# A change to a kernel

A Trainium2 kernel in Tile. Each change is traced through the code before it is run; then its result is given, and at the end why.

## The inputs

From the reference program:

~~~python
D_MODEL = 1024
BATCH = 1
SEQ = 1024
DEPTH = 1
SB_HEADS = 8
SB_HEAD_DIM = 64
SB_WIDTH = SB_HEADS * SB_HEAD_DIM
SB_BLOCK = 128
GLA_HEADS = 4
GLA_DK = 64
GLA_DV = 128
GLA_KW = GLA_HEADS * GLA_DK
GLA_VW = GLA_HEADS * GLA_DV
GLA_RANK = 16
GLA_TAU = 16.0
GLA_CHUNK = 64
D_FF = 2816
CONV_WIDTH = 3
EPS = 1e-6
IN_SIZES = (SB_WIDTH, SB_WIDTH, SB_WIDTH,
            GLA_KW, GLA_KW, GLA_VW, GLA_VW,
            GLA_RANK,
            D_MODEL, D_MODEL)
IN_TOTAL = sum(IN_SIZES)
kernel_name = "hybrid_stickbreak_gla_convffn"
_drawn_inputs = setup_inputs
def setup_inputs(seed: int = 0) -> dict:
    key = jax.random.key(seed)
    ks = jax.random.split(key, 16)
    f32 = jnp.float32
    def nrm(k, shape, scale):
        return jax.random.normal(k, shape, f32) * scale
    return {
        "x": jax.random.normal(ks[0], (BATCH, SEQ, D_MODEL), f32),
        "norm_mix_g": 1.0 + nrm(ks[1], (DEPTH, D_MODEL), 0.02),
        "w_in": nrm(ks[2], (DEPTH, D_MODEL, IN_TOTAL), D_MODEL ** -0.5),
        "b_gate": nrm(ks[3], (DEPTH, 2, D_MODEL), 0.02),
        "w_alpha_up": nrm(ks[4], (DEPTH, GLA_RANK, GLA_KW), GLA_RANK ** -0.5),
        "b_alpha": nrm(ks[5], (DEPTH, GLA_KW), 0.1),
        "gla_norm_g": 1.0 + nrm(ks[6], (DEPTH, GLA_VW), 0.02),
        "w_branch_sb": nrm(ks[7], (DEPTH, SB_WIDTH, D_MODEL), SB_WIDTH ** -0.5),
        "w_branch_gla": nrm(ks[8], (DEPTH, GLA_VW, D_MODEL), GLA_VW ** -0.5),
        "w_out": nrm(ks[9], (DEPTH, D_MODEL, D_MODEL), D_MODEL ** -0.5),
        "norm_ffn_g": 1.0 + nrm(ks[10], (DEPTH, D_MODEL), 0.02),
        "w_ffn_in": nrm(ks[11], (DEPTH, D_MODEL, 2 * D_FF), D_MODEL ** -0.5),
        "conv_w": nrm(ks[12], (DEPTH, CONV_WIDTH, D_FF), CONV_WIDTH ** -0.5),
        "conv_b": nrm(ks[13], (DEPTH, D_FF), 0.01),
        "w_ffn_out": nrm(ks[14], (DEPTH, D_FF, D_MODEL), D_FF ** -0.5),
        "norm_final_g": 1.0 + nrm(ks[15], (D_MODEL,), 0.02),
    }
def setup_inputs(seed=0):
    import zlib
    import numpy as np
    out = dict(_drawn_inputs(seed))
    spreads = {}
    factors = {'norm_mix_g': 3.195,
     'b_gate': 8.0,
     'b_alpha': 3.611,
     'gla_norm_g': 8.0,
     'norm_ffn_g': 11.425,
     'conv_b': 31.669,
     'norm_final_g': 8.188}
    for name, (base, spread) in spreads.items():
        noise = np.random.default_rng([zlib.crc32(name.encode()), seed]).standard_normal(out[name].shape)
        drawn = base * np.exp(spread * noise) if base else spread * noise
        out[name] = __import__('jax').numpy.asarray(drawn.astype(out[name].dtype))
    for name, factor in factors.items():
        out[name] = (out[name] * factor).astype(out[name].dtype)
    return out
~~~

## The kernel

This version passes the check below. Parts that the changes do not touch are left out, as marked.

~~~python
from contextlib import ExitStack
import concourse.bass as bass
import concourse.tile as tile
from concourse import mybir
from concourse.masks import make_identity
from concourse._compat import with_exitstack
F32 = mybir.dt.float32
F32R = mybir.dt.float32r
AF = mybir.ActivationFunctionType
ALU = mybir.AluOpType
PSUM = bass.MemoryType.PSUM
DRAM = bass.MemoryType.DRAM
P = 128
D = 1024
S = 1024
NT = S // P
NK = D // P
HALF = 512
SBH, SBD = 8, 64
GH, GK, GV = 4, 64, 128
RANK = 16
DFF = 2816
NF = DFF // P
EPS = 1e-6
TAU = 16.0
C_SQ, C_SK, C_SV = 0, 512, 1024
C_GQ, C_GK, C_GV, C_GR, C_GA = 1536, 1792, 2048, 2560, 3072
C_GATE = 3088
GROUPS = [(f, min(3, NF - f)) for f in range(0, NF, 3)]
@with_exitstack
def block_kernel(ctx: ExitStack, tc: tile.TileContext, x, norm_mix_g, w_in, b_gate, w_alpha_up, b_alpha,
                 gla_norm_g, w_branch_sb, w_branch_gla, w_out, norm_ffn_g, w_ffn_in, conv_w, conv_b,
                 w_ffn_out, norm_final_g, out):
    nc = tc.nc
    x, out = x[0], out[0]
    w_in, w_alpha_up, w_out = w_in[0], w_alpha_up[0], w_out[0]
    w_branch_sb, w_branch_gla = w_branch_sb[0], w_branch_gla[0]
    w_ffn_in, w_ffn_out = w_ffn_in[0], w_ffn_out[0]
    uid = [0]
    def nm(s):
# ... lines 41 to 48 stand in the diff
    def mul(o, a, b):
        nc.vector.tensor_tensor(out=o, in0=a, in1=b, op=ALU.mult)
    def add(o, a, b):
        nc.vector.tensor_tensor(out=o, in0=a, in1=b, op=ALU.add)
    def split(h, l, src):
        nc.scalar.copy(h, src)
        sub(l, src, h.bitcast(F32))
    ident = cp.tile([P, P], F32, tag="ident", name="ident")
    make_identity(nc, ident)
    ones = cp.tile([P, P], F32, tag="ones", name="ones")
    nc.gpsimd.memset(ones, 1.0)
    eps = cp.tile([P, 1], F32, tag="eps", name="eps")
    nc.gpsimd.memset(eps, EPS)
    def wslab(src, view, shape):
        raw = wp.tile([P, 1024], F32, tag="wraw", name=nm("wraw"))
        nc.sync.dma_start(raw.rearrange(view, **shape), src)
        h = wp.tile([P, 1024], F32R, tag="wh", name=nm("wh"))
        l = wp.tile([P, 1024], F32R, tag="wl", name=nm("wl"))
        split(h, l, raw)
        return h.rearrange(view, **shape), l.rearrange(view, **shape)
    def wcols(w, c0, nk=NK):
        c = 1024 // nk
        return wslab(w[:, c0:c0 + c].rearrange("(k p) c -> p k c", p=P), "p (k c) -> p k c", dict(k=nk))
    def wrows(w, k0, c0):
        return wslab(w[k0 * P:(k0 + 2) * P, c0:c0 + 512].rearrange("(k p) c -> p k c", p=P),
                     "p (k c) -> p k c", dict(k=2))
    vecs = [(b_gate.rearrange("a b (k p) -> (a b k) p", p=P), 16),
            (b_alpha.rearrange("a (k p) -> (a k) p", p=P), 2),
            (gla_norm_g.rearrange("a (k p) -> (a k) p", p=P), 4),
            (conv_w.rearrange("a b (k p) -> (a b k) p", p=P), 3 * NF),
            (conv_b.rearrange("a (k p) -> (a k) p", p=P), NF)]
    NV = sum(n for _, n in vecs)
    V_BG, V_BA, V_GG, V_CW, V_CB = 0, 16, 18, 22, 22 + 3 * NF
# ... lines 82 to 89 stand in the diff
        ss = pool.tile([P, 1], F32, tag="ss", name=nm("ss"), bufs=2)
        nc.scalar.activation(dst, src, AF.Square, accum_out=ss)
        rs = pool.tile([P, 1], F32, tag="rs", name=nm("rs"), bufs=2)
        nc.scalar.activation(rs, ss, AF.Sqrt, bias=eps, scale=1.0 / D)
        ri = pool.tile([P, 1], F32, tag="ri", name=nm("ri"), bufs=2)
        nc.vector.reciprocal(ri, rs)
        nc.vector.scalar_tensor_tensor(out=dst, in0=src, scalar=ri, in1=g, op0=ALU.mult, op1=ALU.mult)
    def turn(src, i, dh, dl):
        for q in range(2):
            pt = bank(*TR)
            for k in range(4):
                nc.tensor.transpose(pt[:, k * P:(k + 1) * P], src[:, (4 * q + k) * P:(4 * q + k + 1) * P], ident)
            pv = pt.rearrange("p (k c) -> p k c", k=4)
            h = dh[:, 4 * q:4 * q + 4, i * P:(i + 1) * P]
            nc.scalar.copy(h, pv)
            sub(dl[:, 4 * q:4 * q + 4, i * P:(i + 1) * P], pv, h.bitcast(F32))
    def fm(wh, wl, rh, rl, nk, half, tag=MM, m=P):
        pt = bank(*tag)
        c = slice(half * HALF, (half + 1) * HALF)
        for k in range(nk):
            for n, (a, b) in enumerate(((wh, rh), (wh, rl), (wl, rh))):
                nc.tensor.matmul(pt, a[:, k, :], b[:, k, c], start=(k == 0 and n == 0), stop=(k == nk - 1 and n == 2))
        return pt
    def tm(lh, ll, slabs, tiles, done):
        nk = 2 * len(slabs)
        pts = [bank(*ALLB[n]) for n in range(len(tiles))]
        for j, mk in enumerate(slabs):
            h, l = mk()
            for n, i in enumerate(tiles):
                for kk in range(2):
                    k = 2 * j + kk
                    t = slice(i * P, (i + 1) * P)
                    for m, (a, b) in enumerate(((lh, h), (lh, l), (ll, h))):
                        nc.tensor.matmul(pts[n], a[:, k, t], b[:, kk, :],
# ... lines 124 to 130 stand in the diff
            xt = st.tile([P, D], F32, tag="xt", name=nm("xt"))
            nc.sync.dma_start(xt, x[i * P:(i + 1) * P, :])
            xn = st.tile([P, D], F32, tag="xn", name=nm("xn"))
            norm_rows(cp, xt, gb, xn, "m")
            turn(xn, i, xh, xl)
        vrow = st.tile([NV, P], F32, tag="vrow", name="vrow", bufs=1)
        r = 0
        for src, n in vecs:
            nc.scalar.dma_start(vrow[r:r + n, :], src)
            r += n
        vcol = cp.tile([P, NV], F32, tag="vcol", name="vcol")
        pt = bank(*PV)
        nc.tensor.transpose(pt[:, 0:NV], vrow, ident[0:NV, 0:NV])
        nc.vector.tensor_copy(vcol, pt[:, 0:NV])
        nbal = cp.tile([P, 2], F32, tag="nbal", name="nbal")
        nc.vector.tensor_scalar(out=nbal, in0=vcol[:, V_BA:V_BA + 2], scalar1=-1.0, scalar2=None, op0=ALU.mult)
    def col(v, i):
        return vcol[:, v + i:v + i + 1]
    osb_d = dp.tile([SBH * SBD, S], F32, tag="osb_d", name="osb_d")
    ogl_d = dp.tile([GH * GV, S], F32, tag="ogl_d", name="ogl_d")
    gate_d = dp.tile([2 * D, S], F32, tag="gate_d", name="gate_d")
    def gate(g):
# ... lines 153 to 162 stand in the diff
            nc.scalar.copy(vt[i][:, :, 0:SBD], pv)
            sub(vt[i][:, :, SBD:P], pv, vt[i][:, :, 0:SBD].bitcast(F32))
        def qk_proj(j):
            t = {n: at.tile([P, S], F32R, tag=n, name=nm(n), bufs=2) for n in ("sq0", "sq1", "kh0", "kh1", "kl")}
            lo, hi = slice(0, 64), slice(64, 128)
            wh, wl = wcols(w_in, C_SQ + j * P)
            for half in range(2):
                c = slice(half * HALF, (half + 1) * HALF)
                pt = fm(wh, wl, xh, xl, NK, half)
                for s_, a, b in (("sq0", lo, hi), ("sq1", hi, lo)):
                    nc.scalar.copy(t[s_][a, c], pt[a])
                    sub(t[s_][b, c], pt[a], t[s_][a, c].bitcast(F32))
            wh, wl = wcols(w_in, C_SK + j * P)
            for half in range(2):
                c = slice(half * HALF, (half + 1) * HALF)
                pt = fm(wh, wl, xh, xl, NK, half)
                for s_, a, b in (("kh0", lo, hi), ("kh1", hi, lo)):
                    nc.scalar.copy(t[s_][a, c], pt[a])
                    nc.scalar.copy(t[s_][b, c], pt[a])
                    sub(t["kl"][a, c], pt[a], t[s_][a, c].bitcast(F32))
            return t
        def attend(j, t):
            for tp in range(NT // 2):
                for e in range(2):
                    sq, kh = t[f"sq{e}"], t[f"kh{e}"]
                    own = slice(e * 64, e * 64 + 64)
                    ng = (2 * tp + 2 + 3) // 4
                    ah = [at.tile([P, 4, 2 * P], F32R, tag="ah", name=nm("ah"), bufs=3) for _ in range(ng)]
                    al = [at.tile([P, 4, 2 * P], F32R, tag="al", name=nm("al"), bufs=3) for _ in range(ng)]
                    for ii in range(2):
                        i = 2 * tp + ii
                        nb = i + 1
                        cuts = [(0, nb)] if nb <= 4 else [(4, nb), (0, 4)]
                        last = None
                        for b0, b1 in cuts:
                            w = (b1 - b0) * P
                            z = bank(*ZZ)
                            cs = slice(b0 * P, b1 * P)
                            ts_ = slice(i * P, (i + 1) * P)
                            nc.tensor.matmul(z[:, 0:w], sq[:, ts_], kh[:, cs], start=True, stop=False)
                            nc.tensor.matmul(z[:, 0:w], sq[own, ts_], t["kl"][own, cs], start=False, stop=True)
                            be = at.tile([P, HALF], F32, tag="be", name=nm("be"), bufs=3)
                            nc.scalar.activation(be[:, 0:w], z[:, 0:w], AF.Sigmoid, scale=SBD ** -0.5)
                            ke = at.tile([P, HALF + 4], F32, tag="ke", name=nm("ke"), bufs=3)
                            nc.scalar.activation(ke[:, 0:w], z[:, 0:w], AF.Sigmoid, scale=-SBD ** -0.5)
# ... lines 208 to 213 left out
                            else:
                                nc.gpsimd.tensor_scalar(out=ke[:, w:w + 1], in0=last[:, 0:1], scalar1=1.0,
                                                        scalar2=0.0, op0=ALU.mult, op1=ALU.add)
                            kr = ke[:, 0:w][:, ::-1]
                            nc.vector.tensor_tensor_scan(out=kr, data0=kr, data1=zero_bc(w),
                                                         initial=ke[:, w:w + 1], op0=ALU.mult, op1=ALU.add)
                            mul(be[:, 0:w], be[:, 0:w], ke[:, 1:w + 1])
                            last = ke
                            g = b0 // 4
                            pt = bank(*TR)
                            for b in range(b0, b1):
                                nc.tensor.transpose(pt[:, (b - b0) * P:(b - b0 + 1) * P],
                                                    be[:, (b - b0) * P:(b - b0 + 1) * P], ident)
                            pv = pt[:, 0:w].rearrange("p (b t) -> p b t", t=P)
                            d = ah[g][:, 0:b1 - b0, ii * P:(ii + 1) * P]
                            nc.scalar.copy(d, pv)
                            sub(al[g][:, 0:b1 - b0, ii * P:(ii + 1) * P], pv, d.bitcast(F32))
                    po = bank(*PV)
                    head = 2 * j + e
                    nb = 2 * tp + 2
                    for b in range(nb):
                        c0 = 0 if b < nb - 1 else P
                        for n, a in enumerate((ah, al)):
                            nc.tensor.matmul(po[:, c0:2 * P], vt[b][:, head, :], a[b // 4][:, b % 4, c0:],
                                             start=(b == 0 and n == 0), stop=(b == nb - 1 and n == 1))
                    ot = at.tile([64, 2 * P], F32, tag="ot", name=nm("ot"), bufs=2)
                    nc.scalar.copy(ot, po[64:128, 0:2 * P])
                    o = at.tile([64, 2 * P], F32, tag="o", name=nm("o"), bufs=2)
                    add(o, po[0:64, 0:2 * P], ot)
                    nc.sync.dma_start(osb_d[head * 64:(head + 1) * 64, tp * 2 * P:(tp + 1) * 2 * P], o)
        zero = cp.tile([P, 1], F32, tag="zero", name="zero")
        nc.gpsimd.memset(zero, 0.0)
        def zero_bc(w):
            return zero.to_broadcast([P, w])
        tm(xh, xl, [lambda k=k: wrows(w_in, 2 * k, C_SV) for k in range(4)], range(NT), v_done)
# ... lines 249 to 260 stand in the diff
        split(aw[:, :, 0:RANK], aw[:, :, RANK:], araw)
        up = gl.tile([2 * RANK, GH * GK], F32, tag="up", name="up")
        nc.sync.dma_start(up[0:RANK, :], w_alpha_up)
        nc.sync.dma_start(up[RANK:, :], w_alpha_up)
        ga = gl.tile([2 * RANK, S], F32, tag="ga", name="ga")
        for half in range(2):
            c = slice(half * HALF, (half + 1) * HALF)
            pt = bank(*MM)
            for k in range(NK):
                for n, b in enumerate((xh, xl)):
                    nc.tensor.matmul(pt[0:2 * RANK], aw[:, k, :], b[:, k, c],
                                     start=(k == 0 and n == 0), stop=(k == NK - 1 and n == 1))
            nc.scalar.copy(ga[:, c], pt[0:2 * RANK])
        def decay(p):
            t1 = gl.tile([P, S], F32, tag="t1", name=nm("t1"))
            t2 = gl.tile([P, S], F32, tag="t2", name=nm("t2"))
            for half in range(2):
                c = slice(half * HALF, (half + 1) * HALF)
                pt = bank(*ZZ)
                nc.tensor.matmul(pt, up[:, p * P:(p + 1) * P], ga[:, c], start=True, stop=True)
                nc.scalar.activation(t1[:, c], pt, AF.Abs, bias=col(V_BA, p))
                nc.scalar.activation(t2[:, c], pt, AF.Relu, bias=nbal[:, p:p + 1], scale=-1.0)
            nc.scalar.activation(t1, t1, AF.Exp, scale=-1.0)
            nc.scalar.activation(t1, t1, AF.Ln, bias=1.0)
            add(t2, t2, t1)
            ncum = gl.tile([P, NT, P], F32, tag="ncum", name=nm("ncum"))
            for n in range(NT):
                nc.vector.tensor_tensor_scan(out=ncum[:, n, :], data0=ones, data1=t2[:, n * P:(n + 1) * P],
                                             initial=0.0, op0=ALU.mult, op1=ALU.add)
            mid, end = ncum[:, :, P // 2 - 1:P // 2], ncum[:, :, P - 1:P]
            dm = gl.tile([P, NT, P], F32, tag="t1", name=nm("dm"))
            de = gl.tile([P, NT, P], F32, tag="t2", name=nm("de"))
            sub(dm, ncum, mid.to_broadcast([P, NT, P]))
            sub(de, ncum, end.to_broadcast([P, NT, P]))
            eq = gl.tile([P, NT, P], F32, tag="eq", name=nm("eq"))
            ek = gl.tile([P, NT, P], F32, tag="ek", name=nm("ek"))
            ee = gl.tile([P, NT, P], F32, tag="ee", name=nm("ee"))
            nc.scalar.activation(eq, dm, AF.Exp, scale=-1.0 / TAU)
            nc.scalar.activation(ek, dm, AF.Exp, scale=1.0 / TAU)
            nc.scalar.activation(ee, de, AF.Exp, scale=1.0 / TAU)
            emid = gl.tile([P, NT], F32, tag="emid", name=nm("emid"), bufs=2)
            eend = gl.tile([P, NT], F32, tag="eend", name=nm("eend"), bufs=2)
            nc.scalar.activation(emid, mid.rearrange("p n o -> p (n o)"), AF.Exp, scale=-1.0 / TAU)
            nc.scalar.activation(eend, end.rearrange("p n o -> p (n o)"), AF.Exp, scale=-1.0 / TAU)
            fl = lambda a: a.rearrange("p n c -> p (n c)")
            return fl(eq), fl(ek), fl(ee), emid, eend
        gv = [gl.tile([P, GH * GV], F32, tag=f"gv{i}", name=f"gv{i}") for i in range(NT)]
        def gv_done(i, pt):
            if i % 2:
                nc.vector.tensor_copy(gv[i], pt)
            else:
                nc.scalar.copy(gv[i], pt)
        def gla_pair(p, dec):
            eq, ek, ee, emid, eend = dec
            qd = gl.tile([P, S], F32, tag="qd", name=nm("qd"))
            ki = gl.tile([P, S], F32, tag="ki", name=nm("ki"))
            ke = gl.tile([P, S], F32, tag="ke", name=nm("ke"))
            wh, wl = wcols(w_in, C_GQ + p * P)
            for half in range(2):
                c = slice(half * HALF, (half + 1) * HALF)
                pt = fm(wh, wl, xh, xl, NK, half)
                nc.vector.scalar_tensor_tensor(out=qd[:, c], in0=pt, scalar=GK ** -0.5, in1=eq[:, c],
                                               op0=ALU.mult, op1=ALU.mult)
            wh, wl = wcols(w_in, C_GK + p * P)
            for half in range(2):
                c = slice(half * HALF, (half + 1) * HALF)
                pt = fm(wh, wl, xh, xl, NK, half)
                mul(ki[:, c], pt, ek[:, c])
                mul(ke[:, c], pt, ee[:, c])
            kt = gl.tile([P, NT, P], F32, tag="kt", name=nm("kt"))
            for q in range(2):
                pt = bank(*TR)
                for n in range(4):
                    i = 4 * q + n
                    nc.tensor.transpose(pt[:, n * P:(n + 1) * P], ke[:, i * P:(i + 1) * P], ident)
                nc.scalar.copy(kt[:, 4 * q:4 * q + 4, :], pt.rearrange("p (n c) -> p n c", n=4))
            sm = gl.tile([P, NT, P], F32, tag="sm", name=nm("sm"))
            st = None
            for n in range(NT - 1):
                pt = bank(*PV)
                nc.tensor.matmul(pt[:, 0:2 * GV], kt[:, n, :], gv[n][:, p * 2 * GV:(p + 1) * 2 * GV],
                                 start=True, stop=True)
                new = gl.tile([P, GV], F32, tag="state", name=nm("state"), bufs=2)
                for e in range(2):
                    r = slice(e * 64, e * 64 + 64)
                    src = pt[r, e * GV:(e + 1) * GV]
                    if st is None:
                        nc.vector.tensor_copy(new[r], src)
                    else:
                        nc.vector.scalar_tensor_tensor(out=new[r], in0=st[r], scalar=eend[r, n:n + 1], in1=src,
                                                       op0=ALU.mult, op1=ALU.add)
                st = new
                nc.gpsimd.tensor_scalar(out=sm[:, n + 1, :], in0=st, scalar1=emid[:, n + 1:n + 2], scalar2=0.0,
                                        op0=ALU.mult, op1=ALU.add)
            for e in range(2):
                h = 2 * p + e
                r = slice(e * 64, e * 64 + 64)
                wh, wl = wcols(w_in, C_GR + h * P)
                rs = gl.tile([P, S], F32, tag="rs", name=nm("rs"))
                for half in range(2):
                    c = slice(half * HALF, (half + 1) * HALF)
                    pt = fm(wh, wl, xh, xl, NK, half)
                    nc.scalar.activation(rs[:, c], pt, AF.Sigmoid)
                    mul(rs[:, c], pt, rs[:, c])
                ot = gl.tile([P, S], F32, tag="ot", name=nm("ot"))
                sq = gl.tile([P, S], F32, tag="sq", name=nm("sq"))
                for half in range(2):
                    c = slice(half * HALF, (half + 1) * HALF)
                    pa = bank(*ZZ)
                    for n in range(4):
                        t = slice((4 * half + n) * P, (4 * half + n + 1) * P)
                        nc.tensor.matmul(pa[:, n * P:(n + 1) * P], ki[r, t], qd[r, t], start=True, stop=True)
                    a = gl.tile([P, 4, P], F32, tag="a", name=nm("a"), bufs=2)
                    nc.scalar.copy(a, pa.rearrange("p (n t) -> p n t", n=4))
                    nc.gpsimd.affine_select(out=a, in_=a, pattern=[[0, 4], [1, P]], compare_op=ALU.is_ge,
                                            fill=0.0, base=0, channel_multiplier=-1)
                    po = bank(*TR)
                    prev = None
                    for n in range(4):
                        i = 4 * half + n
                        t = slice(i * P, (i + 1) * P)
                        d = po[:, n * P:(n + 1) * P]
                        m = nc.tensor.matmul(d, gv[i][:, h * GV:(h + 1) * GV], a[:, n, :], start=True, stop=(i == 0))
                        if prev is not None:
                            after(m, prev)
                        prev = m
                        if i > 0:
                            prev = nc.tensor.matmul(d, sm[r, i, :], qd[r, t], start=False, stop=True)
                    nc.scalar.copy(ot[:, c], po)
                    nc.scalar.activation(sq[:, c], po, AF.Square)
                for half in range(2):
                    c = slice(half * HALF, (half + 1) * HALF)
                    pm = bank(*ZZ)
                    nc.tensor.matmul(pm, ones, sq[:, c], start=True, stop=True)
                    nc.scalar.activation(sq[:, c], pm, AF.Sqrt, bias=eps, scale=1.0 / GV)
                    nc.vector.reciprocal(sq[:, c], sq[:, c])
                    nc.vector.scalar_tensor_tensor(out=ot[:, c], in0=ot[:, c], scalar=col(V_GG, h), in1=sq[:, c],
                                                   op0=ALU.mult, op1=ALU.mult)
                    mul(ot[:, c], ot[:, c], rs[:, c])
                nc.sync.dma_start(ogl_d[h * P:(h + 1) * P, :], ot)
        def after(b, a):
            tc.add_manual_dep(b.ins, a.ins.name,
                              mybir.DependencyInfo(mybir.DependencyClass.NoSync, mybir.DependencyReason.DATA),
                              reason="bank order")
        d0 = decay(0)
# ... lines 406 to 523 stand in the diff
def kernel(**inputs):
    import numpy as _np
    import concourse.bacc as _bacc
    import concourse.tile as _tile
    from concourse import mybir as _mybir
    from concourse.bass_utils import run_bass_kernel_spmd as _run
    nc = _bacc.Bacc("TRN2", target_bir_lowering=False, num_devices=1)
    arrays, args = {}, []
    for name in _INS:
        a = _np.ascontiguousarray(inputs[name])
        arrays[f"in_{name}_dram"] = a
        args.append(nc.dram_tensor(f"in_{name}_dram", a.shape, _mybir.dt.from_np(a.dtype), kind="ExternalInput").ap())
    for i, (shape, dtype) in enumerate(_OUTS):
        dt = _mybir.dt.from_np(_np.dtype(dtype))
        args.append(nc.dram_tensor(f"out_{i}_dram", shape, dt, kind="ExternalOutput").ap())
    with _tile.TileContext(nc) as tc:
        block_kernel(tc, *args)
    r = _run(nc, [arrays], core_ids=[0])
    return r.results[0]["out_0_dram"]
~~~

## The check

Each version is built for the chip and then run in the instruction-level simulator with its race detector on. The run must end, and the outputs must be finite and agree with the reference within bounds. A version can fail by a data race, a semaphore race, a deadlock, NaN or inf, wrong values, a read of memory that it has not written, or a refusal by the build. The simulator fills memory that was never written with NaN and refuses most reads of bytes that still belong to an earlier tile. Tile gives a tile its slot at its first write; tiles of one tag take their slots in the order in which the code first writes them, while other ready work may be reordered; a deadlock over slots is found when the kernel is built.

## Change 1, to the kernel above

~~~diff
--- before.py
+++ after.py
@@ -41,8 +41,6 @@
         uid[0] += 1
         return f"{s}_{uid[0]}"
     cp = ctx.enter_context(tc.tile_pool(name="cp", bufs=1))
-    xp = ctx.enter_context(tc.tile_pool(name="xp", bufs=1))
-    wp = ctx.enter_context(tc.tile_pool(name="wp", bufs=2))
     dp = ctx.enter_context(tc.tile_pool(name="dp", bufs=1, space=DRAM))
     def sub(o, a, b):
         nc.vector.tensor_tensor(out=o, in0=a, in1=b, op=ALU.subtract)
@@ -82,8 +80,11 @@
     ps = ctx.enter_context(tc.tile_pool(name="ps", bufs=1, space=PSUM))
     def bank(tag, n):
         return ps.tile([P, 512], F32, tag=tag, name=nm(tag), bufs=n)
-    MM, ZZ, TR, PV = ("mm", 3), ("zz", 2), ("tr", 2), ("pv", 1)
-    ALLB = [MM, ZZ, TR, MM, ZZ, TR, MM, PV]
+    MM, ZZ, TR, PV = ("mm", 2), ("zz", 2), ("tr", 2), ("pv", 2)
+    ALLB = [MM, ZZ, TR, PV, MM, ZZ, TR, PV]
+    hp = ExitStack()
+    xp = hp.enter_context(tc.tile_pool(name="xp", bufs=1, reuse_waits="tile"))
+    wp = hp.enter_context(tc.tile_pool(name="wp", bufs=2, reuse_waits="tile"))
     xh = xp.tile([P, NK, S], F32R, tag="xh", name="xh_mix")
     xl = xp.tile([P, NK, S], F32R, tag="xl", name="xl_mix")
     def norm_rows(pool, src, g, dst, tag):
@@ -124,7 +125,7 @@
                                          start=(k == 0 and m == 0), stop=(k == nk - 1 and m == 2))
         for n, i in enumerate(tiles):
             done(i, pts[n])
-    with tc.tile_pool(name="st", bufs=3) as st:
+    with tc.tile_pool(name="st", bufs=3, reuse_waits="tile") as st:
         gb = st.tile([P, D], F32, tag="gb", name="gb_mix", bufs=1)
         nc.scalar.dma_start(gb, norm_mix_g.to_broadcast([P, D]))
         for i in range(NT):
@@ -153,10 +154,10 @@
         wh, wl = wcols(w_in, C_GATE + g * P)
         for half in range(2):
             pt = fm(wh, wl, xh, xl, NK, half)
-            sg = cp.tile([P, HALF], F32, tag="sg", name=nm("sg"), bufs=2)
+            sg = xp.tile([P, HALF], F32, tag="sg", name=nm("sg"), bufs=2)
             nc.scalar.activation(sg, pt, AF.Sigmoid, bias=col(V_BG, g))
             nc.sync.dma_start(gate_d[g * P:(g + 1) * P, half * HALF:(half + 1) * HALF], sg)
-    with tc.tile_pool(name="at", bufs=1) as at:
+    with tc.tile_pool(name="at", bufs=1, reuse_waits="tile") as at:
         vt = [at.tile([P, SBH, P], F32R, tag=f"v{i}", name=f"v{i}") for i in range(NT)]
         def v_done(i, pt):
             pv = pt.rearrange("p (h d) -> p h d", h=SBH)
@@ -249,12 +250,11 @@
         t = qk_proj(0)
         for j in range(SBH // 2):
             nxt = qk_proj(j + 1) if j + 1 < SBH // 2 else None
-            if nxt is None:
-                for g in range(3):
-                    gate(g)
+            for g in range(2 * j, 2 * j + 2):
+                gate(g)
             attend(j, t)
             t = nxt
-    with tc.tile_pool(name="gl", bufs=1) as gl:
+    with tc.tile_pool(name="gl", bufs=1, reuse_waits="tile") as gl:
         araw = gl.tile([P, NK, RANK], F32, tag="araw", name="araw")
         nc.sync.dma_start(araw, w_in[:, C_GA:C_GA + RANK].rearrange("(k p) c -> p k c", p=P))
         aw = gl.tile([P, NK, 2 * RANK], F32R, tag="aw", name="aw")
@@ -406,118 +406,233 @@
         tm(xh, xl, [lambda k=k: wrows(w_in, 2 * k, C_GV) for k in range(4)], range(NT), gv_done)
         gla_pair(0, d0)
         gla_pair(1, decay(1))
-        for g in range(3, 16):
+        for g in range(8, 16):
             gate(g)
-    with tc.tile_pool(name="yp", bufs=1) as yp:
-        oh, ol = {}, {}
-        for nme, src in (("sb", osb_d), ("gl", ogl_d)):
-            oh[nme] = yp.tile([P, 4, S], F32R, tag="oh" + nme, name="oh" + nme)
-            ol[nme] = yp.tile([P, 4, S], F32R, tag="ol" + nme, name="ol" + nme)
-            for k in range(4):
-                raw = yp.tile([P, S], F32, tag="oraw", name=nm("oraw"), bufs=2)
-                nc.sync.dma_start(raw, src[k * P:(k + 1) * P, :])
-                split(oh[nme][:, k, :], ol[nme][:, k, :], raw)
-        yh = xp.tile([P, NK, S], F32R, tag="xh", name="yh")
-        yl = xp.tile([P, NK, S], F32R, tag="xl", name="yl")
-        for i2 in range(NK // 2):
-            ws = {"sb": wcols(w_branch_sb, i2 * 256, 4), "gl": wcols(w_branch_gla, i2 * 256, 4)}
-            for ii in range(2):
-                i = 2 * i2 + ii
-                for half in range(2):
-                    c = slice(half * HALF, (half + 1) * HALF)
+    hp.close()
+    qp = ExitStack()
+    qpool = qp.enter_context(tc.tile_pool(name="qp", bufs=1, reuse_waits="tile"))
+    w2 = qp.enter_context(tc.tile_pool(name="w2", bufs=1, reuse_waits="tile"))
+    def quad(tag, n):
+        return [qpool.tile([P, 4, HALF], F32R, tag=tag, name=nm(tag), bufs=n) for _ in range(2)]
+    def piece(src):
+        h = w2.tile([P, HALF], F32R, tag="h2", name=nm("h2"), bufs=9)
+        l = w2.tile([P, HALF], F32R, tag="l2", name=nm("l2"), bufs=9)
+        hv, lv = (a.rearrange("p (k c) -> p k c", k=src.shape[1]) if len(src.shape) == 3 else a for a in (h, l))
+        split(hv, lv, src)
+        return h, l
+    def raw4():
+        return w2.tile([P, 1024], F32, tag="r4", name=nm("r4"), bufs=3)
+    def mac(pt, ops, k, n, first, last):
+        (wh, wl), (rh, rl) = ops
+        for kk in range(k):
+            for m, (a, b) in enumerate(((wh, rh), (wh, rl), (wl, rh))):
+                nc.tensor.matmul(pt, a(kk), b(kk), start=first and kk == 0 and m == 0,
+                                 stop=last and kk == k - 1 and m == 2)
+    AA, BB, CC, DD = ("mm", 2), ("zz", 2), ("tr", 2), ("pv", 2)
+    qa = {}
+    h_d = dp.tile([S, D], F32, tag="h_d", name="h_d")
+    with tc.tile_pool(name="mid", bufs=1, reuse_waits="tile") as mid:
+        gf = mid.tile([P, D], F32, tag="gf", name="gf")
+        nc.scalar.dma_start(gf, norm_ffn_g.to_broadcast([P, D]))
+        yq = {}
+        def merge(th):
+            o = {}
+            for b, src in enumerate((osb_d, ogl_d)):
+                o[b] = quad("qk", 6)
+                for k in range(4):
+                    raw = mid.tile([P, HALF], F32, tag="oraw", name=nm("oraw"), bufs=2)
+                    nc.sync.dma_start(raw, src[k * P:(k + 1) * P, th * HALF:(th + 1) * HALF])
+                    split(o[b][0][:, k, :], o[b][1][:, k, :], raw)
+            for i2 in range(NK // 2):
+                raws = []
+                for w in (w_branch_sb, w_branch_gla):
+                    raw = raw4().rearrange("p (k c) -> p k c", k=4)
+                    nc.sync.dma_start(raw, w[:, i2 * 256:(i2 + 1) * 256].rearrange("(k p) c -> p k c", p=P))
+                    raws.append(raw)
+                for ii in range(2):
+                    i = 2 * i2 + ii
+                    if i % 4 == 0:
+                        yq[th, i // 4] = quad("qs", 8)
                     y = []
-                    for b, nme in enumerate(("sb", "gl")):
-                        wh, wl = (a[:, :, ii * P:(ii + 1) * P] for a in ws[nme])
-                        sg = yp.tile([P, HALF], F32, tag="sgr", name=nm("sgr"), bufs=4)
+                    for b in range(2):
+                        sg = mid.tile([P, HALF], F32, tag="sgr", name=nm("sgr"), bufs=3)
                         g = b * NK + i
-                        nc.sync.dma_start(sg, gate_d[g * P:(g + 1) * P, c])
-                        pt = fm(wh, wl, oh[nme], ol[nme], 4, half)
+                        nc.sync.dma_start(sg, gate_d[g * P:(g + 1) * P, th * HALF:(th + 1) * HALF])
+                        h, l = piece(raws[b][:, :, ii * P:(ii + 1) * P])
+                        pt = bank(*(AA if b == 0 else BB))
+                        mac(pt, ([lambda k, a=a: a[:, k * P:(k + 1) * P] for a in (h, l)],
+                                 [lambda k, a=a: a[:, k, :] for a in o[b]]), 4, HALF, True, True)
                         mul(sg, pt, sg)
                         y.append(sg)
-                    nc.gpsimd.tensor_tensor(out=y[0], in0=y[0], in1=y[1], op=ALU.add)
-                    split(yh[:, i, c], yl[:, i, c], y[0])
-    with tc.tile_pool(name="ff", bufs=1) as ff:
-        hr = [ff.tile([P, D], F32, tag=f"hr{i}", name=f"hr{i}") for i in range(NT)]
-        gf = ff.tile([P, D], F32, tag="gb", name="gb_ffn")
-        nc.sync.dma_start(gf, norm_ffn_g.to_broadcast([P, D]))
-        for i in range(NT):
-            nc.sync.dma_start(hr[i], x[i * P:(i + 1) * P, :])
+                    add(y[0], y[0], y[1])
+                    yh, yl = yq[th, i // 4]
+                    split(yh[:, i % 4, :], yl[:, i % 4, :], y[0])
+        def project(th):
+            hr = {}
+            for i in range(4 * th, 4 * th + 4):
+                hr[i] = mid.tile([P, D], F32, tag="hr", name=nm("hr"), bufs=4)
+                nc.sync.dma_start(hr[i], x[i * P:(i + 1) * P, :])
+            if th == 0:
+                qa["11"], qa["12"] = quad("qk", 6), quad("qk", 6)
+            else:
+                qa["22"] = quad("qk", 6)
+                qa["s1"], qa["s2"], qa["s3"], qa["s4"] = (quad("qs", 8) for _ in range(4))
+            for dh in range(2):
+                c = slice(dh * HALF, (dh + 1) * HALF)
+                ws = []
+                for k in range(0, NK, 2):
+                    raw = raw4().rearrange("p (k c) -> p k c", k=2)
+                    nc.sync.dma_start(raw, w_out[k * P:(k + 2) * P, c].rearrange("(k p) c -> p k c", p=P))
+                    ws += [piece(raw[:, 0, :]), piece(raw[:, 1, :])]
+                for n, i in enumerate(range(4 * th, 4 * th + 4)):
+                    t = slice(n * P, (n + 1) * P)
+                    pt = bank(*(AA if n % 2 == 0 else BB))
+                    for k in range(NK):
+                        yh, yl = yq[th, k // 4]
+                        for m, (a, b) in enumerate(((yh, ws[k][0]), (yh, ws[k][1]), (yl, ws[k][0]))):
+                            nc.tensor.matmul(pt, a[:, k % 4, t], b, start=(k == 0 and m == 0),
+                                             stop=(k == NK - 1 and m == 2))
+                    add(hr[i][:, c], pt, hr[i][:, c])
+                    if dh == 1:
+                        finish(th, i, hr[i])
+        def finish(th, i, hr):
+            nc.sync.dma_start(h_d[i * P:(i + 1) * P, :], hr)
+            hn = mid.tile([P, D], F32, tag="hn", name=nm("hn"), bufs=1)
+            norm_rows(cp, hr, gf, hn, "f")
+            n = i % 4
+            t = slice(n * P, (n + 1) * P)
+            raw = []
+            for q in range(2):
+                pt = bank(*(CC if q == 0 else DD))
+                for k in range(4):
+                    nc.tensor.transpose(pt[:, k * P:(k + 1) * P], hn[:, (4 * q + k) * P:(4 * q + k + 1) * P], ident)
+                pv = pt.rearrange("p (k c) -> p k c", k=4)
+                if th == 0:
+                    h, l = qa["11" if q == 0 else "12"]
+                    split(h[:, :, t], l[:, :, t], pv)
+                else:
+                    r = mid.tile([P, 4, P], F32, tag=f"a2{q}", name=nm("a2"), bufs=1)
+                    nc.scalar.copy(r, pv)
+                    raw.append(r)
+            if th == 1:
+                a21, a22 = raw
+                s = [mid.tile([P, 4, P], F32, tag=f"s{j}", name=nm("s"), bufs=1) for j in range(4)]
+                (a11h, a11l), (a12h, a12l) = ((a[:, :, t].bitcast(F32) for a in qa[n_]) for n_ in ("11", "12"))
+                h, l = qa["22"]
+                split(h[:, :, t], l[:, :, t], a22)
+                add(s[0], a21, a22)
+                g = nc.gpsimd.tensor_tensor
+                sub(s[2], a11h, a21)
+                add(s[2], s[2], a11l)
+                sub(s[1], a22, s[2])
+                sub(s[3], a12h, s[1])
+                add(s[3], s[3], a12l)
+                for j in (1, 0, 2, 3):
+                    h, l = qa[f"s{j + 1}"]
+                    split(h[:, :, t], l[:, :, t], s[j])
+        merge(0)
+        project(0)
+        merge(1)
+        project(1)
+    act_d = dp.tile([DFF, S], F32, tag="act_d", name="act_d")
+    with tc.tile_pool(name="ff", bufs=1, reuse_waits="tile") as ff:
+        def half2(tag, n=2):
+            return ff.tile([P, HALF], F32, tag=tag, name=nm(tag), bufs=n)
+        for f in range(NF):
+            ra, rg = raw4(), raw4()
+            for r, c0 in ((ra, f * P), (rg, DFF + f * P)):
+                nc.sync.dma_start(r.rearrange("p (k c) -> p k c", k=NK),
+                                  w_ffn_in[:, c0:c0 + P].rearrange("(k p) c -> p k c", p=P))
+            b11, b21, b12, b22 = ra[:, :HALF], ra[:, HALF:], rg[:, :HALF], rg[:, HALF:]
+            p11 = piece(b11)
+            t1 = half2("t", 4)
+            sub(t1, b12, b11)
+            t2 = half2("t", 4)
+            sub(t2, b22, t1)
+            p2 = piece(t2)
+            p1 = piece(t1)
+            t3 = half2("t", 4)
+            sub(t3, b22, b12)
+            p3 = piece(t3)
+            t4 = half2("t", 4)
+            sub(t4, b21, t2)
+            p4 = piece(t4)
+            p21, p22 = piece(b21), piece(b22)
+            pa, pb, pc, pd = bank(*AA), bank(*BB), bank(*CC), bank(*DD)
+            def prod(pt, w, a, first):
+                mac(pt, ([lambda k, v=v: v[:, k * P:(k + 1) * P] for v in w],
+                         [lambda k, v=v: v[:, k, :] for v in qa[a]]), 4, HALF, first, True)
+            av = ff.tile([P, S + 2], F32, tag="av", name=nm("av"), bufs=1)
+            nc.gpsimd.memset(av[:, 0:2], 0.0)
+            c = half2("c", 2)
+            u = half2("u", 2)
+            prod(pa, p11, "11", True)
+            nc.scalar.copy(c, pa)
+            prod(pb, p2, "s2", True)
+            add(u, pb, c)
+            prod(pc, p1, "s1", True)
+            prod(pb, p3, "s3", False)
+            add(c, pb, c)
+            cv = ff.tile([P, S], F32, tag="cv", name=nm("cv"), bufs=2)
+            g2 = half2("g2", 2)
+            add(g2, pc, c)
+            prod(pd, p4, "22", True)
+            add(av[:, 2 + HALF:], pd, c)
+            prod(pa, p21, "12", False)
+            nc.scalar.copy(av[:, 2:2 + HALF], pa)
+            prod(pc, p22, "s4", False)
+            add(u, pc, u)
+            nc.scalar.activation(cv, av[:, 0:S], AF.Identity, scale=col(V_CW, f), bias=col(V_CB, f))
+            for i in (1, 2):
+                nc.vector.scalar_tensor_tensor(out=cv, in0=av[:, i:i + S], scalar=col(V_CW, i * NF + f), in1=cv,
+                                               op0=ALU.mult, op1=ALU.add)
+            nc.scalar.activation(cv, cv, AF.Gelu_apprx_tanh)
+            mul(cv[:, :HALF], cv[:, :HALF], u)
+            mul(cv[:, HALF:], cv[:, HALF:], g2)
+            nc.sync.dma_start(act_d[f * P:(f + 1) * P, :], cv)
+    qp.close()
+    with tc.tile_pool(name="fo", bufs=1, reuse_waits="tile") as fo:
+        gfin = fo.tile([P, D], F32, tag="gb", name="gb_fin")
+        nc.scalar.dma_start(gfin, norm_final_g[None, :].to_broadcast([P, D]))
+        KT = 9
         for th in range(2):
             tiles = range(4 * th, 4 * th + 4)
-            pts = {}
-            for n, i in enumerate(tiles):
+            hr = {}
+            for i in tiles:
+                hr[i] = fo.tile([P, D], F32, tag="hr", name=nm("hr"), bufs=4)
+                nc.scalar.dma_start(hr[i], h_d[i * P:(i + 1) * P, :])
+            pts = {(i, dh): bank(*(AA, BB, CC, DD)[2 * (i % 2) + dh]) for i in tiles for dh in range(2)}
+            ops = []
+            def rank(f, i):
+                w, a = ops[f]
+                t = slice((i % 4) * P, (i % 4 + 1) * P)
                 for dh in range(2):
-                    pts[i, dh] = bank(*ALLB[2 * n + dh])
-            for k in range(NK):
-                raw_h, raw_l = wslab(w_out[k * P:(k + 1) * P, :], "p (o c) -> p o c", dict(o=2))
-                for i in tiles:
-                    t = slice(i * P, (i + 1) * P)
-                    for dh in range(2):
-                        for m, (a, b) in enumerate(((yh, raw_h), (yh, raw_l), (yl, raw_h))):
-                            nc.tensor.matmul(pts[i, dh], a[:, k, t], b[:, dh, :],
-                                             start=(k == 0 and m == 0), stop=(k == NK - 1 and m == 2))
+                    c = slice(dh * HALF, (dh + 1) * HALF)
+                    for m, (x_, y_) in enumerate(((0, 0), (0, 1), (1, 0))):
+                        nc.tensor.matmul(pts[i, dh], a[x_][:, t], w[y_][:, c], start=(f == 0 and m == 0),
+                                         stop=(f == NF - 1 and m == 2))
+            for f in range(NF):
+                raw = fo.tile([P, D], F32, tag="wraw", name=nm("wraw"), bufs=3)
+                nc.sync.dma_start(raw, w_ffn_out[f * P:(f + 1) * P, :])
+                ar = fo.tile([P, HALF], F32, tag="araw", name=nm("araw"), bufs=3)
+                nc.sync.dma_start(ar, act_d[f * P:(f + 1) * P, th * HALF:(th + 1) * HALF])
+                w = [fo.tile([P, D], F32R, tag=f"w{j}", name=nm("w"), bufs=12) for j in range(2)]
+                a = [fo.tile([P, HALF], F32R, tag=f"a{j}", name=nm("a"), bufs=12) for j in range(2)]
+                split(*a, ar)
+                split(*w, raw)
+                ops.append((w, a))
+                if f < NF - KT:
+                    for i in tiles:
+                        rank(f, i)
             for i in tiles:
+                for f in range(NF - KT, NF):
+                    rank(f, i)
                 for dh in range(2):
                     c = slice(dh * HALF, (dh + 1) * HALF)
                     add(hr[i][:, c], pts[i, dh], hr[i][:, c])
-        hh = xp.tile([P, NK, S], F32R, tag="xh", name="hh")
-        hl = xp.tile([P, NK, S], F32R, tag="xl", name="hl")
-        for i in range(NT):
-            hn = ff.tile([P, D], F32, tag="hn", name=nm("hn"), bufs=1)
-            norm_rows(cp, hr[i], gf, hn, "f")
-            turn(hn, i, hh, hl)
-        gfin = ff.tile([P, D], F32, tag="gb", name="gb_fin")
-        nc.sync.dma_start(gfin, norm_final_g[None, :].to_broadcast([P, D]))
-        for f0, nf in GROUPS:
-            ah, al = [], []
-            for f in range(f0, f0 + nf):
-                wh, wl = wcols(w_ffn_in, f * P)
-                av = ff.tile([P, S + 2], F32, tag="av", name=nm("av"), bufs=1)
-                nc.gpsimd.memset(av[:, 0:2], 0.0)
-                for half in range(2):
-                    pt = fm(wh, wl, hh, hl, NK, half)
-                    nc.scalar.copy(av[:, 2 + half * HALF:2 + (half + 1) * HALF], pt)
-                cv = ff.tile([P, S], F32, tag="cv", name=nm("cv"), bufs=1)
-                nc.vector.tensor_scalar(out=cv, in0=av[:, 0:S], scalar1=col(V_CW, f), scalar2=col(V_CB, f),
-                                        op0=ALU.mult, op1=ALU.add)
-                for i in (1, 2):
-                    nc.vector.scalar_tensor_tensor(out=cv, in0=av[:, i:i + S], scalar=col(V_CW, i * NF + f), in1=cv,
-                                                   op0=ALU.mult, op1=ALU.add)
-                nc.scalar.activation(cv, cv, AF.Gelu_apprx_tanh)
-                wh, wl = wcols(w_ffn_in, DFF + f * P)
-                h = ff.tile([P, S], F32R, tag="ah", name=nm("ah"), bufs=5)
-                l = ff.tile([P, S], F32R, tag="al", name=nm("al"), bufs=5)
-                for half in range(2):
-                    c = slice(half * HALF, (half + 1) * HALF)
-                    pt = fm(wh, wl, hh, hl, NK, half)
-                    mul(cv[:, c], pt, cv[:, c])
-                    split(h[:, c], l[:, c], cv[:, c])
-                ah.append(h)
-                al.append(l)
-            wos = []
-            for f in range(f0, f0 + nf):
-                raw = wp.tile([P, D], F32, tag="wraw", name=nm("woraw"))
-                nc.sync.dma_start(raw, w_ffn_out[f * P:(f + 1) * P, :])
-                h = ff.tile([P, D], F32R, tag="woh", name=nm("woh"), bufs=3)
-                l = ff.tile([P, D], F32R, tag="wol", name=nm("wol"), bufs=3)
-                split(h, l, raw)
-                wos.append((h, l))
-            last = f0 + nf == NF
-            for i in range(NT):
-                t = slice(i * P, (i + 1) * P)
-                for dh in range(2):
-                    c = slice(dh * HALF, (dh + 1) * HALF)
-                    pt = bank(*(ZZ if dh == 0 else TR))
-                    for n in range(nf):
-                        h, l = wos[n]
-                        for m, (a, b) in enumerate(((ah[n], h), (ah[n], l), (al[n], h))):
-                            nc.tensor.matmul(pt, a[:, t], b[:, c], start=(n == 0 and m == 0),
-                                             stop=(n == nf - 1 and m == 2))
-                    add(hr[i][:, c], pt, hr[i][:, c])
-                if last:
-                    hn = ff.tile([P, D], F32, tag="hn", name=nm("fin"), bufs=1)
-                    norm_rows(cp, hr[i], gfin, hn, "o")
-                    nc.sync.dma_start(out[i * P:(i + 1) * P, :], hn)
+                o = fo.tile([P, D], F32, tag="o", name=nm("o"), bufs=2)
+                norm_rows(cp, hr[i], gfin, o, "o")
+                nc.sync.dma_start(out[i * P:(i + 1) * P, :], o)
 _INS = ["x", "norm_mix_g", "w_in", "b_gate", "w_alpha_up", "b_alpha", "gla_norm_g", "w_branch_sb", "w_branch_gla",
         "w_out", "norm_ffn_g", "w_ffn_in", "conv_w", "conv_b", "w_ffn_out", "norm_final_g"]
 _OUTS = [((1, S, D), "float32")]
~~~

### Trace

1. Hunks in order.
   - Pools `xp` and `wp` move from `ctx` into an `ExitStack` `hp`, with `reuse_waits="tile"`.
   - PSUM tags go from 3/2/2/1 to 2/2/2/2, and `ALLB` is reordered.
   - Pools `st`, `at` and `gl` gain `reuse_waits`.
   - `sg` moves from `cp` to `xp`.
   - Gates 0..7 run two per `j` in attention, and 8..15 run after the GLA pairs.
   - The tail is rewritten. `hp.close()` is followed by pools `qpool` (tags `qk` with 6, `qs` with 8) and `w2` (`h2`, `l2`, `r4`), pool `mid` with `merge`/`project`/`finish`, a seven-product FFN in `ff`, and a final product in `fo`. DRAM tiles `h_d` and `act_d` are added.

2. PSUM and `ALLB`. The tags total 2+2+2+2 = 8 tiles of [P,512] F32, each 2 KiB, so the 8 banks are exactly filled. `ALLB` names each tag twice, so `tm` holds eight live banks without asking any tag for a third. `po = bank(*PV)` and the GLA state bank gain one slot each, and `fm` under `mm` loses one, but it holds only one at a time. This closes.

3. Gates. `range(2 * j, 2 * j + 2)` for j = 0..3 gives 0..7, then `range(8, 16)` gives the rest: 16 groups, each written once into `gate_d`. They read `xh`/`xl`, which stay live until `hp.close()`. `sg` has two slots, and each is freed by its store. Coverage is complete.

4. Space while `mid` is open, per partition.
   - `qk` is 6 x 8192 = 49152 and `qs` is 8 x 8192 = 65536.
   - `h2` and `l2` are 9 x 2048 each = 36864, and `r4` is 3 x 4096 = 12288.
   - `mid`: `gf` 4096, `oraw` 4096, `sgr` 6144, `hr` 16384, `hn` 4096, `a20`/`a21` 4096, `s0..s3` 8192, together 47104.
   - The sum is 210944.
   - `cp`: `ident` 512, `ones` 512, `vcol` 110 x 4 = 440 padded to 448, and `eps`, `nbal`, `zero` and six norm scalars at 32 each = 288. That is 1760.
   - The total is 212704 against 208 x 1024 = 212992, the usable figure the Trainium skill's SBUF page gives approximately. By this count it just fits, with a margin of only a hundred bytes or so.

5. The `qk` tag, with 6 slots. `quad` makes two tiles per call (h and l).
   - `merge(0)`: `o[0]` and `o[1]` take 4 slots, leaving 2 free.
   - `project(0)`: `qa["11"], qa["12"] = quad("qk", 6), quad("qk", 6)` gives 4 tiles, first written in `finish` by `split(h[:, :, t], l[:, :, t], pv)`. Two take the free slots, and two take slots of `merge(0)`'s `o`, whose last read is at i = 7 of `merge(0)`. No cycle arises here.
   - `merge(1)`: `o[b] = quad("qk", 6)` for b = 0, 1 asks for 4 more tiles.

6. Are "11" and "12" free by `merge(1)`? They are read in `finish` for th = 1 through `a[:, :, t].bitcast(F32) for a in qa[n_]`, and in `ff` by `prod(pa, p11, "11", True)` and `prod(pa, p21, "12", False)` up to f = 21. Those reads come after `merge(1)`, so 4 of the 6 slots are held throughout and 2 remain.

7. Can `merge(1)` run with 2 slots? `o[0]` h and l take them, with splits for k = 0..3. `o[1]` h is first written at `split(o[b][0][:, k, :], ...)` for b = 1 and needs a seventh slot. `o[0]` is read by `mac` with b = 0 for all i = 0..7, so it is released only after i = 7.

8. Could the scheduler run all eight b = 0 products ahead of b = 1? Each product writes a `zz` or `mm` bank and is evacuated by `mul(sg, pt, sg)` into `sgr`, which has 3 slots. At i = 0, b = 0 takes one `sgr` tile. The b = 1 tile is filled by its gate load, but its `mul` needs the product with `o[1]`. `add(y[0], y[0], y[1])` therefore waits, so neither `sgr` tile is released. At i = 1 the b = 0 tile takes the third slot, and its b = 1 tile needs a fourth. Tag order puts that tile ahead of the b = 0 tile of i = 2. The b = 0 product for i = 2 can therefore not be evacuated, and i = 7 is never completed. The cycle is: `o[1]` waits for `o[0]` to be released, `o[0]` for its i = 7 product to run, that product for a bank, that bank for `sgr`, and `sgr` for `o[1]`. The weight pieces then also run short: nine `h2` slots cannot hold the stalled b = 1 pieces plus the b = 0 pieces whose products wait for a bank.

9. Could `merge(1)`'s tiles take slots before "11" and "12"? Tiles of one tag are first written in code order, and `finish` for i = 0..3 stands before `merge(1)`. They cannot, and even a reordering inside `merge(1)` keeps the four tiles of "11" and "12" ahead. `reuse_waits` changes what a reuse waits on, and in any case no slot can be given while its tile still has pending readers.

10. The `qs` tag, with 8 slots. `yq[0,*]` takes 4 and `yq[1,*]` takes 4. In `project(1)` the s tiles want 8. S2 and S1 take `yq[0]`'s slots. S3 and S4 wait for `yq[1]`, whose last reads are the products of i = 7 at dh = 1. Those products use `mm`/`zz` banks freed by the `hr` adds and need no `finish` result, so they can go ahead. This one closes by reordering.

11. Algebra of the seven products.
    - `s[0]` = A21+A22, `s[2]` = A11-A21, `s[1]` = A22-`s[2]`, `s[3]` = A12-`s[1]`.
    - `t1` = B12-B11, `t2` = B22-`t1`, `t3` = B22-B12, `t4` = B21-`t2`.
    - `pa` ends as A11B11+A12B21. `c` becomes A11B11+S2T2+S3T3, and `g2` adds S1T1.
    - The second half of `av` adds A22·`t4`, and `u` adds `pc` holding S1T1+S4B22.
    - Each matches the four blocks wanted. `prod(pb, p3, "s3", False)` and its like continue on bits already set; the Trainium skill's PSUM page says a stop flag has no effect on hardware and that hardware allows a synchronised mid-group read.

12. Pool `fo`: 8 banks are live, and `w`/`a` have 12 slots against 9 deferred entries, so no shortage shows. The space is 96+48+12+6+16+8+4 = 190 KiB plus `cp`, which fits.

13. Weighing. The algebra and the space both hold by the counts above. The `qk` demand in `merge(1)` is eight simultaneously live tiles over six slots, with no release possible before the need. That is certain on every schedule and is found while the kernel is built, before any value is computed. The forecast is a slot deadlock at the first write of `o[1]` in `merge(1)`.

Verdict before the run: it deadlocks (chance of passing: 4 in 100).

### Result

The version deadlocked.

~~~text
DeadlockException: Deadlock detected!
Tile sgr_1194_6565 (needed by I-6566, InstDMACopy from kernel.py::460) is waiting for a slot of tag 'sgr' of pool 'mid' (bufs=3); all of that tag's slots are held by sgr_1182_6502, sgr_1186_6522, sgr_1190_6545.
Tile oraw_1176_6488 (needed by I-6489, InstDMACopy from kernel.py::444) is waiting for a slot of tag 'oraw' of pool 'mid' (bufs=2); all of that tag's slots are held by oraw_1174_6480, oraw_1175_6484.
Tile qk_1172_6478 (needed by I-6482, InstTensorCopy from kernel.py::52) is waiting for a slot of tag 'qk' of pool 'qp' (bufs=6); all of that tag's slots are held by qk_1090_6076, qk_1091_6077, qk_1092_6078, qk_1093_6079, qk_1166_6460, qk_1167_6461.
Tile mm_1223_6690 (needed by I-6691, InstMatmult from kernel.py::429) is waiting for a slot of tag 'mm' of pool 'ps' (bufs=2); all of that tag's slots are held by mm_1203_6598, mm_1211_6641.
Tile r4_1273_6888 (needed by I-6889, InstDMACopy from kernel.py::485) is waiting for a slot of tag 'r4' of pool 'w2' (bufs=3); all of that tag's slots are held by r4_1236_6770, r4_1237_6772, r4_1268_6878.
Tile h2_1243_6796 (needed by I-6798, InstTensorCopy from kernel.py::52) is waiting for a slot of tag 'h2' of pool 'w2' (bufs=9); all of that tag's slots are held by h2_1187_6524, h2_1195_6567, h2_1205_6614, h2_1213_6657, h2_1221_6686, h2_1225_6706, h2_1229_6729, h2_1233_6749, h2_1239_6776.
If the tiles on a line above must be live at the same time, raise bufs= for their tag or give some of them another tag.
  line 654, in kernel: with _tile.TileContext(nc) as tc:
~~~

## Why change 1 failed

Another version passed the same check. Against the failing version:

~~~diff
--- before.py
+++ after.py
@@ -531,13 +531,14 @@
                     h, l = qa[f"s{j + 1}"]
                     split(h[:, :, t], l[:, :, t], s[j])
         merge(0)
+        merge(1)
         project(0)
-        merge(1)
         project(1)
     act_d = dp.tile([DFF, S], F32, tag="act_d", name="act_d")
     with tc.tile_pool(name="ff", bufs=1, reuse_waits="tile") as ff:
         def half2(tag, n=2):
             return ff.tile([P, HALF], F32, tag=tag, name=nm(tag), bufs=n)
+        turnstile = [0]
         for f in range(NF):
             ra, rg = raw4(), raw4()
             for r, c0 in ((ra, f * P), (rg, DFF + f * P)):
@@ -558,30 +559,25 @@
             sub(t4, b21, t2)
             p4 = piece(t4)
             p21, p22 = piece(b21), piece(b22)
-            pa, pb, pc, pd = bank(*AA), bank(*BB), bank(*CC), bank(*DD)
-            def prod(pt, w, a, first):
+            def prod(w, a):
+                turnstile[0] += 1
+                pt = bank(*(AA, BB, CC, DD)[turnstile[0] % 4])
                 mac(pt, ([lambda k, v=v: v[:, k * P:(k + 1) * P] for v in w],
-                         [lambda k, v=v: v[:, k, :] for v in qa[a]]), 4, HALF, first, True)
+                         [lambda k, v=v: v[:, k, :] for v in qa[a]]), 4, HALF, True, True)
+                return pt
             av = ff.tile([P, S + 2], F32, tag="av", name=nm("av"), bufs=1)
             nc.gpsimd.memset(av[:, 0:2], 0.0)
-            c = half2("c", 2)
-            u = half2("u", 2)
-            prod(pa, p11, "11", True)
-            nc.scalar.copy(c, pa)
-            prod(pb, p2, "s2", True)
-            add(u, pb, c)
-            prod(pc, p1, "s1", True)
-            prod(pb, p3, "s3", False)
-            add(c, pb, c)
             cv = ff.tile([P, S], F32, tag="cv", name=nm("cv"), bufs=2)
-            g2 = half2("g2", 2)
-            add(g2, pc, c)
-            prod(pd, p4, "22", True)
-            add(av[:, 2 + HALF:], pd, c)
-            prod(pa, p21, "12", False)
-            nc.scalar.copy(av[:, 2:2 + HALF], pa)
-            prod(pc, p22, "s4", False)
-            add(u, pc, u)
+            c, u, g2 = half2("c", 2), half2("u", 2), half2("g2", 2)
+            nc.scalar.copy(c, prod(p11, "11"))
+            add(u, prod(p2, "s2"), c)
+            add(g2, prod(p3, "s3"), u)
+            add(av[:, 2 + HALF:], prod(p4, "22"), g2)
+            pt = prod(p1, "s1")
+            add(g2, pt, g2)
+            add(u, pt, u)
+            add(av[:, 2:2 + HALF], prod(p21, "12"), c)
+            add(u, prod(p22, "s4"), u)
             nc.scalar.activation(cv, av[:, 0:S], AF.Identity, scale=col(V_CW, f), bias=col(V_CB, f))
             for i in (1, 2):
                 nc.vector.scalar_tensor_tensor(out=cv, in0=av[:, i:i + S], scalar=col(V_CW, i * NF + f), in1=cv,
~~~

The message's `qk` line is the root. `merge` takes `o[b] = quad("qk", 6)` twice, so it needs 4 of the 6 slots. Before `merge(1)`, `project(0)` has taken 4 tiles for `qa["11"], qa["12"]`, and `finish` at th = 1 and the FFN still read them. That makes 8 live tiles over 6 slots. The held tiles fit: qk_1090 to qk_1093 are the `qa` tiles, qk_1166 and qk_1167 are `o[0]`, and qk_1172 is the first tile of `o[1]`.

`o[0]` is released only after i = 7, and that point cannot be reached. The b = 1 products lack `o[1]`, so `add(y[0], y[0], y[1])` waits and `sgr` fills with both tiles of i = 0 and the first of i = 1. mm_1203 and mm_1211 (i = 2, 3) then cannot be evacuated, and mm_1223 (i = 4) waits. The `oraw`, `h2` and `r4` lines follow from the same stall.

The passing version also rewrites the order and the banks of the seven FFN products. Those lines take no `qk` tile and stand after `project(1)`, so they do not bear on this cycle. The repair moves `merge(1)` ahead of `project(0)`. Each merge's 4 tiles are dead before all the `qa` tiles are needed, and "11", "12" and "22" then fill exactly 6. This cures the cycle. The deciding rules are the code's `bufs` counts and the stated rule that tiles of one tag are first written in code order.

On a chip. The build stops while the instructions are being ordered, so no program exists and nothing reaches a chip.

The trace in hindsight. The forecast was right. Steps 5 to 8 decided it: 4 + 4 live `qk` tiles over 6 slots, with `o[1]` short of a seventh slot. The message confirms step 8 in detail: `sgr` is held by three tiles with the b = 1 tile of i = 1 waiting, the i = 2 product is stuck in `mm`, and of the nine `h2` slots six hold b = 1 pieces. The passing version keeps the pools and sizes of steps 4 and 12 and the `qs` demand of step 10, so its pass settles those doubts. Step 11's algebra for the failing version's form was not run.

To carry over. When stages share a tag, count the tiles an earlier stage leaves live for later readers plus those the next stage needs at once, and compare with `bufs`. Then check whether the next stage can release its first tiles without its last ones, through its small evacuation tags as well.
